# A change to a kernel

A Trainium2 kernel in raw Bass. Each change is traced through the code before it is run; then its result is given, and at the end why.

## The inputs

From the reference program:

~~~python
D_MODEL = 2048
BATCH = 1
SEQ = 256
DEPTH = 1
ATTN_HEAD_DIM = 128
ATTN_HEADS = D_MODEL // ATTN_HEAD_DIM
ATTN_WIDTH = ATTN_HEADS * ATTN_HEAD_DIM
MOBA_BLOCK = 256
MOBA_TOPK = 3
QUERY_CHUNK = 32
SSM_EXPAND = 2
SSM_INNER = SSM_EXPAND * D_MODEL
SSM_HEAD_DIM = 64
SSM_HEADS = SSM_INNER // SSM_HEAD_DIM
SSM_GROUPS = 8
SSM_STATE = 128
SSM_CONV = 4
SSM_CHUNK = 128
SSM_CONV_DIM = SSM_INNER + 2 * SSM_GROUPS * SSM_STATE
N_BRANCHES = 2
D_FF = 4 * D_MODEL
IN_SPLITS = (ATTN_WIDTH, ATTN_WIDTH, ATTN_WIDTH, SSM_INNER, SSM_CONV_DIM, SSM_HEADS, N_BRANCHES * D_MODEL)
IN_COLS = 3 * ATTN_WIDTH + SSM_INNER + SSM_CONV_DIM + SSM_HEADS + N_BRANCHES * D_MODEL
EPS = 1e-6
NEG_INF = -1e30
kernel_name = "hybrid_moba_ssd_gated_block"
_drawn_inputs = setup_inputs
def setup_inputs(seed: int = 0) -> dict:
    key = jax.random.key(seed)
    ks = jax.random.split(key, 18)
    f32 = jnp.float32
    def normal(k, shape, scale):
        return jax.random.normal(k, shape, f32) * scale
    x = normal(ks[0], (BATCH, SEQ, D_MODEL), 1.0)
    mix_norm_w = 1.0 + normal(ks[1], (DEPTH, D_MODEL), 0.02)
    w_in = normal(ks[2], (DEPTH, D_MODEL, IN_COLS), D_MODEL ** -0.5)
    q_norm_w = 1.0 + normal(ks[3], (DEPTH, ATTN_HEAD_DIM), 0.02)
    k_norm_w = 1.0 + normal(ks[4], (DEPTH, ATTN_HEAD_DIM), 0.02)
    conv_w = normal(ks[5], (DEPTH, SSM_CONV, SSM_CONV_DIM), SSM_CONV ** -0.5)
    conv_b = normal(ks[6], (DEPTH, SSM_CONV_DIM), 0.01)
    dt0 = jnp.exp(jax.random.uniform(ks[7], (DEPTH, SSM_HEADS), f32, math.log(1e-3), math.log(1e-1)))
    dt_bias = dt0 + jnp.log(-jnp.expm1(-dt0))
    a_log = jnp.log(jax.random.uniform(ks[8], (DEPTH, SSM_HEADS), f32, 1.0, 16.0))
    d_skip = 1.0 + normal(ks[9], (DEPTH, SSM_HEADS), 0.02)
    ssm_norm_w = 1.0 + normal(ks[10], (DEPTH, SSM_INNER), 0.02)
    w_attn_out = normal(ks[11], (DEPTH, ATTN_WIDTH, D_MODEL), ATTN_WIDTH ** -0.5)
    w_ssm_out = normal(ks[12], (DEPTH, SSM_INNER, D_MODEL), SSM_INNER ** -0.5)
    w_out = normal(ks[13], (DEPTH, D_MODEL, D_MODEL), D_MODEL ** -0.5)
    mlp_norm_w = 1.0 + normal(ks[14], (DEPTH, D_MODEL), 0.02)
    w_up = normal(ks[15], (DEPTH, D_MODEL, D_FF), D_MODEL ** -0.5)
    w_down = normal(ks[16], (DEPTH, D_FF, D_MODEL), D_FF ** -0.5)
    return {"x": x, "mix_norm_w": mix_norm_w, "w_in": w_in, "q_norm_w": q_norm_w, "k_norm_w": k_norm_w,
            "conv_w": conv_w, "conv_b": conv_b, "dt_bias": dt_bias, "a_log": a_log, "d_skip": d_skip,
            "ssm_norm_w": ssm_norm_w, "w_attn_out": w_attn_out, "w_ssm_out": w_ssm_out, "w_out": w_out,
            "mlp_norm_w": mlp_norm_w, "w_up": w_up, "w_down": w_down}
def setup_inputs(seed=0):
    import zlib
    import numpy as np
    out = dict(_drawn_inputs(seed))
    spreads = {}
    factors = {'mix_norm_w': 3.267,
     'q_norm_w': 8.0,
     'k_norm_w': 8.0,
     'conv_b': 7.886,
     'd_skip': 200.0,
     'ssm_norm_w': 16.128,
     'mlp_norm_w': 10.126}
    for name, (base, spread) in spreads.items():
        noise = np.random.default_rng([zlib.crc32(name.encode()), seed]).standard_normal(out[name].shape)
        drawn = base * np.exp(spread * noise) if base else spread * noise
        out[name] = __import__('jax').numpy.asarray(drawn.astype(out[name].dtype))
    for name, factor in factors.items():
        out[name] = (out[name] * factor).astype(out[name].dtype)
    return out
~~~

## The kernel

This version passes the check below. Parts that the changes do not touch are left out, as marked.

~~~python
import concourse.bass as bass
from concourse import mybir
from contextlib import ExitStack
D = 2048
T = 256
P = 128
NTOK = T // P
HD = 128
NH = D // HD
INNER = 2 * D
SHD = 64
SNH = INNER // SHD
GROUPS = 8
HG = SNH // GROUPS
# ... lines 15 to 17 left out
Q0, K0, V0 = 0, D, 2 * D
# ... lines 19 to 22 left out
COLS = 512
KT = D // P
UK = 2
US = KT // UK
SLOTS = 4
LEAD = 3
XLEAD = 2
B_QKV = 0
# ... lines 31 to 36 left out
def build(nc, x, mix_norm_w, w_in, q_norm_w, k_norm_w, conv_w, conv_b, dt_bias, a_log, d_skip, ssm_norm_w,
# ... lines 38 to 41 left out
    u16 = mybir.dt.uint16
# ... lines 43 to 45 left out
    x, w_in, w_attn_out, w_ssm_out = x[0], w_in[0], w_attn_out[0], w_ssm_out[0]
    w_out, w_up, w_down, out = w_out[0], w_up[0], w_down[0], out[0]
    ctx = ExitStack()
    with ctx:
        BASE = 16512
        KB = 1024
        at = {"RAW": 0, "HI": 16 * KB, "LO": 32 * KB, "A": 48 * KB, "B": 80 * KB, "C": 112 * KB, "D": 144 * KB,
              "E": 164 * KB, "W": 180 * KB}
        def sb(name, region, off, shape, dt=f32):
            return nc.alloc_sbuf_tensor_at(name, shape, dt, offset=BASE + at[region] + off)
        raw = [sb(f"raw{s}", "RAW", 4096 * s, [P, UK, COLS]) for s in range(SLOTS)]
        whi = [sb(f"whi{s}", "HI", 4096 * s, [P, UK, COLS], f32r) for s in range(SLOTS)]
        wlo = [sb(f"wlo{s}", "LO", 4096 * s, [P, UK, COLS], f32r) for s in range(SLOTS)]
        xT_hi = sb("xT_hi", "A", 0, [P, KT, T], f32r)
        xT_lo = sb("xT_lo", "A", 16 * KB, [P, KT, T], f32r)
# ... lines 61 to 67 left out
        q_st = sb("q_st", "C", 0, [P, NTOK, COLS])
        k_st = sb("k_st", "C", 4 * KB, [P, NTOK, COLS])
        v_st = sb("v_st", "C", 8 * KB, [P, NTOK, COLS])
        sq = sb("sq", "C", 12 * KB, [P, 8, HD])
        qT = sb("qT", "C", 16 * KB, [P, 4, T])
        kT = sb("kT", "C", 20 * KB, [P, 4, T])
        qk_half = sb("qk_half", "E", 0, [P, 2, NTOK, COLS], u16)
# ... lines 75 to 80 stand in the diff
        dist_i = sb("dist_i", "C", 24 * KB + 4608, [P, 3 * P], i32)
        p_half = sb("p_half", "C", 24 * KB + 4608, [P, 2, 3 * P], u16)
        p_tiles = sb("p_tiles", "C", 24 * KB + 6144, [P, 2, 3, P], u16)
        xs = sb("xs", "C", 0, [P, GROUPS, NTOK, GW])
        sT_hi = sb("sT_hi", "C", 0, [P, 2 * KT, T], f32r)
        fT_hi = sb("fT_hi", "C", 0, [P, KT, T], f32r)
        fT_lo = sb("fT_lo", "C", 16 * KB, [P, KT, T], f32r)
# ... lines 88 to 90 left out
        BT = sb("BT", "D", 0, [P, GROUPS, T])
        CT = sb("CT", "D", 8 * KB, [P, GROUPS, T])
        sgate = sb("sgate", "D", 0, [P, NTOK, D])
        x_in = sb("x_in", "E", 0, [P, NTOK, D])
# ... lines 95 to 106 left out
        M = sb("M", "W", 0, [P, HG, P])
# ... lines 108 to 117 left out
        y_half = [sb(f"y_half{i}", "W", 4 * KB * i, [P, 2, NTOK, GW], u16) for i in range(2)]
        y_tiles = [sb(f"y_tiles{i}", "W", 8 * KB + 4 * KB * i, [P, 2, NTOK * 4, P], u16) for i in range(2)]
# ... lines 120 to 136 left out
            t = sb(name, "W", woff[0], shape, dt)
# ... lines 138 to 143 left out
        NPAR = 306
        par = small("par", [P, NPAR])
        MIX_C, MLP_C, SSM_C, CB_C, QN_C, KN_C, CW_C = 0, 16, 32, 64, 112, 113, 114
# ... lines 147 to 160 left out
        acumT = sb("acumT", "W", 12 * KB, [P, T])
        arows = nc.dram_tensor("arows", [NTOK, GROUPS, HG, P], f32, kind="Internal").ap()
        dtd = small("dtd", [P, SNH])
        eac = small("eac", [P, SNH])
        cw = small("cw", [P, 4, 4])
        cb = small("cb", [P, 4])
        gss = small("gss", [P, 2])
        grs = small("grs", [P, 2])
        hss = small("hss", [P, NTOK, 4])
# ... lines 170 to 176 stand in the diff
            return 3 if (i, kk) == (0, 1) else X_BANK[i]
        ps = [ctx.enter_context(nc.psum_tensor(f"ps{i}", [P, 512], f32)) for i in range(8)]
        SETS = [(ps[0], ps[1]), (ps[2], ps[3]), (ps[4], ps[5])]
        def sem(name):
            return ctx.enter_context(nc.semaphore(name))
        raw_in = [sem(f"raw_in{s}") for s in range(SLOTS)]
# ... lines 183 to 185 left out
        hi_ready = sem("hi_ready")
        lo_ready = sem("lo_ready")
        unit_used = sem("unit_used")
        set_free = [sem(f"set_free{k}") for k in range(3)]
        x_loaded = [sem(f"x_loaded{c}") for c in range(5)]
# ... lines 191 to 194 left out
        const_step = sem("const_step")
        const_ready = sem("const_ready")
        mix_loaded = sem("mix_loaded")
        mix_T = sem("mix_T")
# ... lines 199 to 204 stand in the diff
        xT_hi_done = sem("xT_hi_done")
        xT_lo_done = sem("xT_lo_done")
        xsq_done = sem("xsq_done")
        xms_done = sem("xms_done")
# ... lines 209 to 217 left out
        dec_exp = sem("dec_exp")
        dt_ready = sem("dt_ready")
        mid_ready = sem("mid_ready")
        arows_stored = sem("arows_stored")
# ... lines 222 to 313 left out
        def fp(ap):
            return ap.bitcast(f32)
        def halves(ap):
            return ap.bitcast(u16).rearrange("p (n a) -> p a n", a=2)
# ... lines 318 to 330 left out
        def _(sp):
            def q_turn(g, a):
                sp.wait_ge(q_halved, g + 1)
                if g:
# ... lines 335 to 340 stand in the diff
                    sp.wait_ge(k_joined, g)
                sp.dma_start_transpose(k_tiles[:, a, :, :], qk_half[:, a, :, :].rearrange("p t n -> p (t n)")) \
                    .then_inc(k_turned, 16)
            def p_turn(n):
# ... lines 345 to 375 left out
            def x_turn(m, a):
# ... lines 377 to 379 left out
                src = x_half_last if m == 11 else x_half
# ... lines 381 to 400 left out
                    .then_inc(y_turned[G % 2], 16)
            def gate_turns(jb, s):
                if jb and s in (0, 1):
# ... lines 404 to 413 stand in the diff
                        r_turn(turn, s - US + 2)
                    if m is not None and s in (2, 3):
# ... lines 416 to 423 stand in the diff
                        k_turn(k, s - 3)
                    if gate is not None:
                        gate_turns(gate, s)
                    if conv is not None:
                        conv_turns(conv, s)
            sp.dma_start(prow[0:KT, 3, :], mix_norm_w[0].rearrange("(a b) -> a b", b=P)).then_inc(mix_loaded, 16)
            for kk in range(UK):
                sp.dma_start(raw[0][:, kk, :], w_in[kk * P:(kk + 1) * P, Q0:Q0 + COLS]) \
                    .then_inc((half_in, raw_in[0])[kk], 16)
            for s in range(1, SLOTS):
# ... lines 434 to 453 stand in the diff
                           probs=({1: 11}, {2: 12, 7: 13}, {4: 14}, {1: 15})[m] if m < 4 else None)
            def load_rows(n, g, c):
                if later(n):
                    sp.wait_ge(seg_raw, n)
                else:
                    sp.wait_ge(arows_stored, 32)
# ... lines 460 to 498 left out
        def _(pe):
            mm = nc.tensor.matmul
            def transpose(dst, src):
                return nc.tensor.transpose(dst, src, ident[:, :])
            def first_unit(hi, lo, between):
                for kk in range(UK):
                    pe.wait_ge(xT_lo_done, kk + 1)
                    pe.wait_ge((half_hi, hi_ready)[kk], 1)
# ... lines 507 to 511 left out
                    pe.wait_ge((half_lo, lo_ready)[kk], 1)
                    for t in range(NTOK):
                        last = mm(SETS[0][t][:, :], hi[:, kk, t * P:(t + 1) * P], wlo[0][:, kk, :], start=False,
                                  stop=False)
                last.then_inc(unit_used, 1)
            def second_unit(hi, lo):
                pe.wait_ge(xT_lo_done, 4)
                pe.wait_ge(hi_ready, 2)
                for t in range(NTOK):
                    for kk in range(UK):
                        for part in (hi, lo):
                            mm(SETS[0][t][:, :], part[:, UK + kk, t * P:(t + 1) * P], whi[1][:, kk, :], start=False,
                               stop=False)
                pe.wait_ge(lo_ready, 2)
                for t in range(NTOK):
                    for kk in range(UK):
# ... lines 528 to 533 stand in the diff
                for s in range(from_unit, US):
                    if ready:
                        ready(s)
                    pe.wait_ge(hi_ready, US * b + s + 1)
                    pe.wait_ge(lo_ready, US * b + s + 1)
                    sl = s % SLOTS
                    for t in range(NTOK):
                        for kk in range(UK):
                            kt = kt0 + s * UK + kk
                            dst = SETS[k][t][:, :]
                            xh = hi[:, kt, t * P:(t + 1) * P]
                            xl = lo[:, kt, t * P:(t + 1) * P]
                            mm(dst, xh, whi[sl][:, kk, :], start=(s == 0 and kk == 0), stop=False)
                            mm(dst, xh, wlo[sl][:, kk, :], start=False, stop=False)
                            last = mm(dst, xl, whi[sl][:, kk, :], start=False, stop=(s == US - 1 and kk == UK - 1))
                        if first and t == 0 and s == US - 1:
                            last.then_inc(first, 1)
                    last.then_inc(unit_used, 1)
                    for f in (after or {}).get(s, ()):
                        f()
            def keep_clock(n):
                for _ in range(n):
                    mm(ps[1][:, 0:P], blank[:, :], blank[:, :], start=True, stop=True)
            pe.wait_ge(blank_ready, 1)
            keep_clock(4)
            pe.wait_ge(const_ready, 1)
            pe.wait_ge(mix_loaded, 16)
            nc.tensor.transpose(ps[0][:, 0:KT], prow[0:KT, 3, :], ident[0:KT, 0:KT]).then_inc(mix_T, 1)
            def x_transposes(i):
# ... lines 563 to 570 stand in the diff
                        for t in range(NTOK):
                            kt = 2 * i + kk
                            last = transpose(ps[x_bank(i, kk)][:, kk * T + t * P:kk * T + (t + 1) * P],
                                             x_in[:, t, kt * P:(kt + 1) * P])
                        if i == 0 and kk == 0:
                            last.then_inc(x_T_first, 1)
                            keep_clock(3)
                    last.then_inc(x_T, 1)
# ... lines 579 to 604 left out
                def f():
                    if later(n):
                        pe.wait_ge(biased, n)
                    mm(ps[6][:, 0:T], qT[:, hh, P:T], kT[:, hh, :], start=True, stop=True)
                    mm(ps[6][:, T:T + P], qT[:, hh, 0:P], kT[:, hh, 0:P], start=True, stop=True).then_inc(scores, 1)
                return f
            def par_transposes():
                pe.wait_ge(par_loaded, 16 * 7)
                pe.wait_ge(xT_lo_done, 6)
                nc.tensor.transpose(ps[4][:, 0:CW_C - MLP_C], prow[0:CW_C - MLP_C, 0, :],
                                    ident[0:CW_C - MLP_C, 0:CW_C - MLP_C])
                for i in range(2):
                    last = nc.tensor.transpose(ps[4][:, 128 * (i + 1):128 * (i + 1) + 96], prow[0:96, 1 + i, :],
                                               ident[0:96, 0:96])
                last.then_inc(par_T, 1)
            def dt_matmuls():
# ... lines 621 to 625 left out
                for kt in range(1, KT):
                    last = mm(ps[6][:, 0:T], dtw_hl[:, kt, :], xT_hi[:, kt, :], start=False, stop=(kt == KT - 1))
                last.then_inc(dt_mm, 1)
            def dt_transposes():
                pe.wait_ge(dtT_ready, 1)
                for t in range(NTOK):
                    last = transpose(ps[7][:, t * P:(t + 1) * P], dtT[:, t * P:(t + 1) * P])
                last.then_inc(dt_back, 1)
            def decay_matmuls():
                pe.wait_ge(dt_ready, 1)
# ... lines 636 to 640 left out
                for c in range(NTOK):
                    last = mm(ps[6][0:SNH, T + c * P:T + (c + 1) * P], la[:, c, :], tri_mid[:, :], start=True,
                              stop=True)
                last.then_inc(dec_mm, 1)
            pe.wait_ge(mix_ready, 1)
            first_unit(xT_hi, xT_lo, x_transposes(1))
# ... lines 647 to 658 stand in the diff
                stream(B_QKV + 3 * g, 0, g, xT_hi, xT_lo, after=a[0])
                stream(B_QKV + 3 * g + 1, 1, g, xT_hi, xT_lo, after=a[1])
                stream(B_QKV + 3 * g + 2, 2, g, xT_hi, xT_lo, after=a[2])
            qkv_group(1)
# ... lines 663 to 681 left out
            def ssd_y(n, c, g):
                def f():
# ... lines 684 to 687 left out
                    for hh in range(HG):
                        last = mm(ps[6][:, hh * SHD:(hh + 1) * SHD], M[:, hh, :], xf[:, hh, :], start=True,
                                  stop=True)
                    last.then_inc(y_mm, 1)
# ... lines 692 to 716 left out
            def m_transposes():
                pe.wait_ge(m_ready, 4)
                for c in range(4):
                    for t in range(NTOK):
                        o = (c % 2) * T + t * P
                        last = transpose(ps[4 + c // 2][:, o:o + P], m_st[:, t, c * P:(c + 1) * P])
# ... lines 723 to 731 left out
            def h_transposes(j):
                def f():
# ... lines 734 to 737 left out
                    for c in range(4):
                        for t in range(NTOK):
                            o = (c % 2) * T + t * P
                            last = transpose(ps[ba + c // 2][:, o:o + P],
# ... lines 742 to 775 left out
        def _(act):
# ... lines 777 to 792 left out
            def block_done(b):
                act.wait_ge(unit_used, US * b + US)
# ... lines 795 to 801 left out
            A(par[:, 0:KT], ps[0][:, 0:KT], ACT.Copy).then_inc(mix_ready, 1)
            act.wait_ge(mix_ready, 1)
            def x_hi(i):
                def f(kks=(0, 1)):
                    if i or 1 in kks:
                        act.wait_ge(x_T, i + 1)
                    else:
                        act.wait_ge(x_T_first, 1)
                    for kk in kks:
                        kt = 2 * i + kk
                        A(xT_hi[:, kt, :], ps[x_bank(i, kk)][:, kk * T:(kk + 1) * T], ACT.Copy,
                          scale=par[:, MIX_C + kt:MIX_C + kt + 1]).then_inc(xT_hi_done, 1)
                return f
            x_hi(0)((0,))
            act.wait_ge(half_in, 16)
            A(whi[0][:, 0, :], raw[0][:, 0, :], ACT.Copy).then_inc(half_hi, 1)
            x_hi(0)((1,))
            act.wait_ge(raw_in[0], 16)
            A(whi[0][:, 1, :], raw[0][:, 1, :], ACT.Copy).then_inc(hi_ready, 1)
# ... lines 821 to 826 stand in the diff
            def dtw_round():
                act.wait_ge(dtw_loaded, 16)
                A(dtw_hl[:, :, 0:SNH], dtw[:, :, :], ACT.Copy).then_inc(dtw_hi_done, 1)
            def par_copy():
                act.wait_ge(par_T, 1)
                A(par[:, MLP_C:CW_C], ps[4][:, 0:CW_C - MLP_C], ACT.Copy)
                A(par[:, CW_C:CW_C + 96], ps[4][:, 128:224], ACT.Copy)
# ... lines 834 to 843 stand in the diff
                return f
            def evac_v(g):
                def f():
                    block_done(B_QKV + 3 * g + 2)
                    if later(g):
                        act.wait_ge(pv, 4 * g)
                    A(v_st[:, 0, :], SETS[2][0][:, :], ACT.Copy, scale=rstd1[:, 0:1])
                    A(v_st[:, 1, :], SETS[2][1][:, :], ACT.Copy, scale=rstd1[:, 1:2]).then_inc(set_free[2], 1)
                return f
            def q_halve(g):
                def f():
                    act.wait_ge(qk_normed, 2 * g + 1)
                    if later(g):
                        act.wait_ge(k_turned, 32 * g)
                    A(qk_half[:, :, :, :].rearrange("p a t n -> p a (t n)"),
                      halves(q_st[:, :, :].rearrange("p t n -> p (t n)")), ACT.Copy).then_inc(q_halved, 1)
                return f
            def copy_qT(g):
                def f():
                    act.wait_ge(q_joined, g + 1)
                    act.wait_ge(const_ready, 2)
                    if later(g):
                        act.wait_ge(scores, 4 * g)
                    A(qT[:, :, :], qk_both[:, :, :], ACT.Copy, scale=par[:, QN_C:QN_C + 1]).then_inc(qT_ready, 1)
                return f
            def k_halve(g):
                def f():
                    act.wait_ge(qk_normed, 2 * g + 2)
                    act.wait_ge(q_turned, 32 * g + 32)
                    A(qk_half[:, :, :, :].rearrange("p a t n -> p a (t n)"),
                      halves(k_st[:, :, :].rearrange("p t n -> p (t n)")), ACT.Copy).then_inc(k_halved, 1)
                return f
            def copy_kT(g):
                def f():
                    act.wait_ge(k_joined, g + 1)
                    if later(g):
                        act.wait_ge(scores, 4 * g)
                    A(kT[:, :, :], qk_both[:, :, :], ACT.Copy, scale=par[:, KN_C:KN_C + 1]).then_inc(kT_ready, 1)
# ... lines 882 to 892 left out
                def f():
                    act.wait_ge(normed, 2 * n + 2)
                    if later(n):
                        act.wait_ge(p_turned, 16 * n)
                    A(p_half[:, :, :], halves(prob[:, :]), ACT.Copy).then_inc(p_halved, 1)
                return f
            def at_hi(n):
                def f():
                    act.wait_ge(pv, n + 1)
                    A(aT_hi[:, bass.ds(n, 1), :].rearrange("p a t -> p (a t)"), ps[7][:, 0:T], ACT.Copy) \
                        .then_inc(aT_hi_done, 1)
# ... lines 904 to 914 left out
            def dt_chain():
# ... lines 916 to 922 left out
                A(dts[3][:, :, :], dts[2][:, :, :], ACT.Exp).then_inc(dt_s, 1)
                act.wait_ge(dt_v, 5)
                A(dts[5][:, :, :], dts[4][:, :, :], ACT.Ln).then_inc(dt_s, 1)
                act.wait_ge(row_loaded, 48)
                A(alog[:, :], alog[:, :], ACT.Exp).then_inc(dt_s, 1)
            def dtT_copy():
                act.wait_ge(dt_mm, 1)
                A(dtT[:, :], ps[6][:, 0:T], ACT.Copy).then_inc(dtT_ready, 1)
            def dec_chain():
                act.wait_ge(dec_mm, 1)
                A(acum[:, :, :].rearrange("p c h -> p (c h)"), ps[6][:, 2 * SNH:4 * SNH], ACT.Copy)
                A(acumT[0:SNH, :], ps[6][0:SNH, T:2 * T], ACT.Copy)
                A(dtd[:, :], ps[6][:, 0:SNH], ACT.Exp)
                A(eac[:, :], ps[6][:, SNH:2 * SNH], ACT.Exp).then_inc(dec_exp, 1)
# ... lines 937 to 946 stand in the diff
                steps(B_QKV + 3 * g, add(a[0], 7, evac_qk(g, 0, q_st)))
                add(a[1], 5, q_halve(g))
                steps(B_QKV + 3 * g + 1, add(a[1], 7, evac_qk(g, 1, k_st)))
                add(a[2], 4, k_halve(g))
                add(a[2], 5, copy_qT(g))
                steps(B_QKV + 3 * g + 2, add(a[2], 7, evac_v(g)))
# ... lines 953 to 955 left out
            def conv_evac(m, k):
                def f():
                    block_done(B_CONV + m)
                    if later(m):
                        act.wait_ge(c_halved, m)
                    A(c_st[:, 0, :], SETS[k][0][:, :], ACT.Copy, scale=rstd1[:, 0:1])
                    A(c_st[:, 1, :], SETS[k][1][:, :], ACT.Copy, scale=rstd1[:, 1:2]).then_inc(set_free[k], 1)
                return f
            def c_halve(m, k, staged):
                def f():
                    act.wait_ge(set_free[k], staged)
                    if later(m):
                        act.wait_ge(c_turned, 32 * m)
                    A(c_half[:, :, :, :].rearrange("p a t n -> p a (t n)"),
                      halves(c_st[:, :, :].rearrange("p t n -> p (t n)")), ACT.Copy).then_inc(c_halved, 1)
# ... lines 971 to 985 left out
                def f():
                    act.wait_ge(c_tap, 12 * m + 12)
                    A(dst, cacc[:, :, :], ACT.Silu).then_inc(c_silu, 1)
                return f
            def x_halve(m):
                def f():
# ... lines 992 to 996 left out
                    dst = x_half_last if isinstance(m, int) and m == 11 else x_half
# ... lines 998 to 1000 left out
            def conv_work(j, k, staged, more=None):
                d = dict(more or {})
                add(d, 0, c_halve(j - 1, 1 - k, staged))
                if not (isinstance(j, int) and j < 2):
                    dst = cacc[:, :, :]
                    if isinstance(j, int) and j < 6:
                        dst = (BT, CT)[(j - 2) // 2][:, 4 * (j % 2):4 * (j % 2) + 4, :]
# ... lines 1008 to 1022 left out
                def f():
                    act.wait_ge(seg_done, n + 1)
                    A(M[:, :, :], M[:, :, :], ACT.Exp).then_inc(dec_done, 1)
# ... lines 1026 to 1036 left out
                def f():
                    block_done(b)
                    for t in range(NTOK):
                        i = A(merged[:, t, bass.ds(j * COLS, COLS)], SETS[1][t][:, :], ACT.Sigmoid,
                              scale=rstd1[:, t:t + 1])
                    i.then_inc(set_free[1], 1)
# ... lines 1043 to 1070 left out
                def f():
                    block_done(b)
                    for t in range(NTOK):
                        i = A(sgate[:, t, bass.ds(j * COLS, COLS)], SETS[k][t][:, :], ACT.Sigmoid,
                              scale=rstd1[:, t:t + 1])
                    i.then_inc(set_free[k], 1)
# ... lines 1077 to 1089 left out
                def f():
                    act.wait_ge(y_joined, G + 1)
                    for c in range(4):
                        kt = 4 * G + c
                        A(sT_hi[:, kt, :], yT[:, c, :], ACT.Copy,
                          scale=par[:, SSM_C + kt:SSM_C + kt + 1]).then_inc(sT_hi_done, 1)
# ... lines 1096 to 1113 left out
                def f():
                    act.wait_ge(m_ready, j + 1)
                    if later(j):
                        act.wait_ge(m_turned, 32 * j)
                    A(m_half[:, :, :, :].rearrange("p a t n -> p a (t n)"),
                      halves(m_st[:, :, :].rearrange("p t n -> p (t n)")), ACT.Copy).then_inc(m_halved, 1)
                return f
            def g_hi(j):
                def f():
                    act.wait_ge(m_joined, j + 1)
                    A(gT_hi[:, bass.ds(4 * j, 4), :], mT[:, :, :], ACT.Copy).then_inc(gT_hi_done, 1)
# ... lines 1125 to 1138 left out
                def f():
                    act.wait_ge(set_free[j % 2], 25 + j // 2)
                    act.wait_ge(h_sq, 2 * j)
                    for t in range(NTOK):
                        A(zs[:, t, :], h[:, t, j * COLS:(j + 1) * COLS], ACT.Square,
                          accum_out=hss[:, t, j:j + 1]).then_inc(h_sq, 1)
# ... lines 1145 to 1157 left out
                def f():
                    act.wait_ge(h_joined, j + 1)
                    for c in range(4):
                        kt = 4 * j + c
                        A(hT_hi[:, kt, :], mT[:, c, :], ACT.Copy,
                          scale=par[:, MLP_C + kt:MLP_C + kt + 1]).then_inc(hT_hi_done, 1)
                return f
            def h_hi(j):
                def f():
                    act.wait_ge(h_T, j - 1)
                    ba = 6 if j % 2 == 0 else 4
                    for c in range(4):
                        kt = 4 * j + c
                        A(hT_hi[:, kt, :], ps[ba + c // 2][:, (c % 2) * T:(c % 2 + 1) * T], ACT.Copy,
                          scale=par[:, MLP_C + kt:MLP_C + kt + 1]).then_inc(hT_hi_done, 1)
# ... lines 1173 to 1189 left out
                def f():
                    act.wait_ge(r_ready, n + 1)
                    if later(n):
                        act.wait_ge(r_turned, 32 * n)
                    A(r_half[:, :, :, :].rearrange("p a t n -> p a (t n)"),
                      halves(r_st[:, :, :].rearrange("p t n -> p (t n)")), ACT.Copy).then_inc(r_halved, 1)
                return f
            def f_hi(n, u):
                def f():
                    act.wait_ge(f_joined, n + 1)
                    A(fT_hi[:, 4 * u:4 * u + 4, :], f_st[:, :, :], ACT.Copy).then_inc(fT_hi_done, 1)
# ... lines 1201 to 1219 left out
        def _(dve):
            V = nc.vector
            def split(b, s):
                if s >= US:
                    b, s = b + 1, s - US
                dve.wait_ge(hi_ready, US * b + s + 1)
                V.tensor_tensor(wlo[s % SLOTS][:, :, :], raw[s % SLOTS][:, :, :], fp(whi[s % SLOTS][:, :, :]),
                                ALU.subtract).then_inc(lo_ready, 1)
# ... lines 1228 to 1235 left out
            def block_done(b):
                dve.wait_ge(unit_used, US * b + US)
            V.memset(blank[:, :], 0.0).then_inc(blank_ready, 1)
            dve.wait_ge(mix_ready, 1)
            def x_lo(i):
                def f(kks=(0, 1)):
                    for kk in kks:
                        kt = 2 * i + kk
                        dve.wait_ge(xT_hi_done, 2 * i + 2 if i else kk + 1)
                        V.scalar_tensor_tensor(xT_lo[:, kt, :], ps[x_bank(i, kk)][:, kk * T:(kk + 1) * T],
                                               par[:, MIX_C + kt:MIX_C + kt + 1], fp(xT_hi[:, kt, :]), ALU.mult,
                                               ALU.subtract).then_inc(xT_lo_done, 1)
# ... lines 1248 to 1250 left out
            V.tensor_tensor(wlo[0][:, 0, :], raw[0][:, 0, :], fp(whi[0][:, 0, :]), ALU.subtract).then_inc(half_lo, 1)
            x_lo(0)((1,))
            dve.wait_ge(hi_ready, 1)
            V.tensor_tensor(wlo[0][:, 1, :], raw[0][:, 1, :], fp(whi[0][:, 1, :]), ALU.subtract).then_inc(lo_ready, 1)
            x_lo(1)()
            for i in range(1, LEAD):
                split(0, i)
            def dtw_rest():
# ... lines 1259 to 1264 stand in the diff
            dtc = [0]
            def link(ins):
                dtc[0] += 1
                ins.then_inc(dt_v, 1)
                return dtc[0]
            def dt_chain():
# ... lines 1271 to 1301 left out
            def dec_chain():
                dve.wait_ge(dec_exp, 1)
                V.tensor_tensor(dtd[:, :], dtd[:, :], dt_[:, 0, :], ALU.mult).then_inc(dt_ready, 1)
            def qk_sums(g, i):
# ... lines 1306 to 1314 left out
            def qk_norm(g, i, st):
                def f():
                    n = 2 * g + i
                    dve.wait_ge(qk_rstd, n + 1)
                    v = st[:, :, :].rearrange("p t (h d) -> p (t h) d", d=HD)
                    V.tensor_tensor(v, v, over(rqk[:, :], 2, HD), ALU.mult).then_inc(qk_normed, 1)
                return f
            def q_join(g):
# ... lines 1323 to 1331 left out
            def k_join(g):
# ... lines 1333 to 1358 left out
            def at_norm(n):
                def f():
# ... lines 1361 to 1363 left out
                    V.tensor_scalar(prob[:, 0:T], prob[:, 0:T], pinv[:, 0:1], None, ALU.mult).then_inc(normed, 1)
# ... lines 1365 to 1367 left out
            def p_join(n):
                def f():
# ... lines 1370 to 1374 left out
                    V.tensor_copy(halves(probT[:, :])[:, :, 0:P], p_tiles[:, :, 2, :]).then_inc(probT_ready, 1)
                return f
            def at_lo(n):
                def f():
                    dve.wait_ge(aT_hi_done, n + 1)
                    V.tensor_tensor(aT_lo[:, bass.ds(n, 1), :].rearrange("p a t -> p (a t)"), ps[7][:, 0:T],
                                    fp(aT_hi[:, bass.ds(n, 1), :].rearrange("p a t -> p (a t)")),
                                    ALU.subtract).then_inc(aT_lo_done, 1)
# ... lines 1383 to 1392 left out
                    put(5 * hh + 2, at_norm(n0 + hh))
                    put(5 * hh + 8, at_lo(n0 + hh))
                return a
# ... lines 1396 to 1404 stand in the diff
                add(a[1], 3, qk_norm(g, 0, q_st))
                add(a[2], 1, qk_sums(g, 1))
                add(a[2], 3, qk_norm(g, 1, k_st))
                add(a[2], 4, q_join(g))
                add(a[2], 7, k_join(g))
# ... lines 1410 to 1424 left out
            def conv_taps(m, half):
                def f():
                    n0 = 12 * m + 6 * half
                    dve.wait_ge(c_first, 2 * m + half + 1)
                    for tp in range(3):
                        for cc in range(2):
# ... lines 1431 to 1434 left out
                            V.scalar_tensor_tensor(cacc[:, c, sh:T], cx[:, c, 0:T - sh], cw[:, 2 - tp, c:c + 1], cacc[:, c, sh:T],
                                                   ALU.mult, ALU.add).then_inc(c_tap, 1)
# ... lines 1437 to 1483 left out
                def f():
                    dve.wait_ge(cbm_done, n + 1)
                    dve.wait_ge(dec_done, n + 1)
                    V.tensor_tensor(M[:, :, :], M[:, :, :], over(cbm[:, :], 1, HG), ALU.mult) \
                        .then_inc(M_ready, 1)
# ... lines 1489 to 1504 left out
                def f():
                    for t in range(NTOK):
                        dve.wait_ge(z_sig, 2 * g + 2)
                        i = V.scalar_tensor_tensor(zs[:, t, :], SETS[0][t][:, :], rstd1[:, t:t + 1], zs[:, t, :],
                                                   ALU.mult, ALU.mult)
                    i.then_inc(set_free[0], 1)
                return f
            def y_gated(g, k):
                def f():
                    dve.wait_ge(y_done, g + 1)
                    dve.wait_ge(set_free[0], 11 + g)
                    v = xs[:, bass.ds(g, 1), :, :].rearrange("p a t n -> p (a t) n")
                    V.tensor_tensor(v, v, zs[:, :, :], ALU.mult).then_inc(yz_done, 1)
# ... lines 1518 to 1571 left out
                def f():
                    for c in range(4):
                        kt = 4 * G + c
                        dve.wait_ge(sT_hi_done, kt + 1)
                        V.scalar_tensor_tensor(sT_lo[:, kt, :], yT[:, c, :], par[:, SSM_C + kt:SSM_C + kt + 1],
                                               fp(sT_hi[:, kt, :]), ALU.mult, ALU.subtract).then_inc(sT_lo_done, 1)
# ... lines 1578 to 1606 left out
                def f():
                    dve.wait_ge(gT_hi_done, j + 1)
                    V.tensor_tensor(gT_lo[:, bass.ds(4 * j, 4), :], mT[:, :, :], fp(gT_hi[:, bass.ds(4 * j, 4), :]),
                                    ALU.subtract).then_inc(gT_lo_done, 1)
# ... lines 1611 to 1642 left out
                def f():
                    for c in range(4):
                        kt = 4 * j + c
                        dve.wait_ge(hT_hi_done, H_DONE[j] + c + 1)
                        V.scalar_tensor_tensor(hT_lo[:, kt, :], mT[:, c, :], par[:, MLP_C + kt:MLP_C + kt + 1],
                                               fp(hT_hi[:, kt, :]), ALU.mult, ALU.subtract).then_inc(hT_lo_done, 1)
# ... lines 1649 to 1670 left out
                def f():
                    dve.wait_ge(set_free[1], 28 + 4 * q)
                    V.tensor_tensor(r_st[:, :, :], r_st[:, :, :], r_st[:, :, :], ALU.mult).then_inc(r_ready, 1)
# ... lines 1674 to 1685 left out
                def f():
                    dve.wait_ge(fT_hi_done, n + 1)
                    V.tensor_tensor(fT_lo[:, 4 * u:4 * u + 4, :], f_st[:, :, :], fp(fT_hi[:, 4 * u:4 * u + 4, :]),
                                    ALU.subtract).then_inc(fT_lo_done, 1)
# ... lines 1690 to 1726 left out
        def _(pool):
            G = nc.gpsimd
# ... lines 1729 to 1752 left out
            def load_params():
# ... lines 1754 to 1758 left out
                    pool.dma_start(prow[r:r + n, 0, :], w.rearrange("(a b) -> a b", b=P)).then_inc(par_loaded, 16)
                for i in range(2):
                    pool.dma_start(prow[0:96, 1 + i, :],
                                  conv_w[0, 2 * i:2 * i + 2, :].rearrange("k (a b) -> (k a) b", b=P)) \
# ... lines 1763 to 1769 stand in the diff
            pool.wait_ge(par_ready, 1)
            G.tensor_scalar(par[:, QN_C:QN_C + 1], par[:, QN_C:QN_C + 1], HD ** -0.5, None, ALU.mult) \
                .then_inc(const_ready, 1)
            def qk_work(g, i, st):
# ... lines 1774 to 1776 left out
                    pool.wait_ge(qk_sum, n)
                v = st[:, :, :].rearrange("p t (h d) -> p (t h) d", d=HD)
                G.tensor_tensor(sq[:, :, :], v, v, ALU.mult).then_inc(qk_sq, 1)
                pool.wait_ge(qk_ms, n + 1)
# ... lines 1781 to 1787 stand in the diff
                qk_work(g, 0, q_st)
                qk_work(g, 1, k_st)
            def conv_par(m, cb_):
                if later(m):
                    pool.wait_ge(c_tap, 12 * m)
                G.tensor_copy(cb[:, :], par[:, bass.ds(CB_C + 4 * cb_, 4)])
# ... lines 1794 to 1821 left out
            pool.wait_ge(dt_ready, 2)
            pool.wait_ge(arows_stored, 32)
# ... lines 1824 to 1864 left out
~~~

## The check

Each version is built for the chip and then run in the instruction-level simulator with its race detector on. The run must end, and the outputs must be finite and agree with the reference within bounds. A version can fail by a data race, a semaphore race, a deadlock, NaN or inf, wrong values, a read of memory that it has not written, or a refusal by the build. The simulator fills memory that was never written with NaN and refuses most reads of bytes that still belong to an earlier tile.

## Change 1, to the kernel above

~~~diff
--- before.py
+++ after.py
@@ -75,6 +75,9 @@
         q_tiles = sb("q_tiles", "E", 4 * KB, [P, 2, NTOK * 4, P], u16)
         k_tiles = sb("k_tiles", "E", 12 * KB, [P, 2, NTOK * 4, P], u16)
         qk_both = sb("qk_both", "E", 8 * KB, [P, 4, T])
+        x2_half = [sb(f"x2_half{c}", "B", 16 * KB + 4 * KB * c, [P, 2, NTOK, COLS], u16) for c in range(2)]
+        x2_tiles = [sb(f"x2_tiles{c}", "B", 24 * KB + 4 * KB * c, [P, 2, NTOK * 4, P], u16) for c in range(2)]
+        x2_st = [sb(f"x2_st{c}", "C", 16 * KB + 4 * KB * c, [P, 4, T]) for c in range(2)]
         prob = sb("prob", "C", 24 * KB, [P, 3 * P])
         probT = sb("probT", "C", 24 * KB + 1536, [P, 3 * P])
         dist = sb("dist", "C", 24 * KB + 3072, [P, 3 * P])
@@ -170,7 +173,7 @@
         hs2 = small("hs2", [P, 2])
         rstd2 = small("rstd2", [P, 2])
         assert BASE + at["W"] + woff[0] <= 229344, (woff[0], 229344 - BASE - at["W"])
-        dts = [sb(f"dts{i}", "C", 12 * KB + 512 * i, [P, NTOK, SNH]) for i in range(8)]
+        dts = [sb(f"dts{i}", "W", 14 * KB + 512 * i, [P, NTOK, SNH]) for i in range(8)]
         xjunk = [sb(f"xjunk{t}", "B", 8 * KB * t, [P, D]) for t in range(NTOK)]
         X_BANK = [6, 7, 4, 5, 2, 3, 6, 7]
         def x_bank(i, kk):
@@ -199,6 +202,9 @@
         mix_ready = sem("mix_ready")
         par_T = sem("par_T")
         par_ready = sem("par_ready")
+        x2_halved = sem("x2_halved")
+        x2_turned = sem("x2_turned")
+        x2_joined = sem("x2_joined")
         x_first = sem("x_first")
         x_T_first = sem("x_T_first")
         x_T = sem("x_T")
@@ -335,6 +341,11 @@
                     sp.wait_ge(q_joined, g)
                 sp.dma_start_transpose(q_tiles[:, a, :, :], qk_half[:, a, :, :].rearrange("p t n -> p (t n)")) \
                     .then_inc(q_turned, 16)
+            def x2_turn(c):
+                sp.wait_ge(x2_halved, c + 1)
+                for a in range(2):
+                    sp.dma_start_transpose(x2_tiles[c][:, a, :, :], x2_half[c][:, a, :, :].rearrange("p t n -> p (t n)")) \
+                        .then_inc(x2_turned, 16)
             def k_turn(g, a):
                 sp.wait_ge(k_halved, g + 1)
                 if g:
@@ -404,10 +415,13 @@
                     y_turn(2 * jb - 2, s)
                 if jb and s in (4, 5):
                     y_turn(2 * jb - 1, s - 4)
-            def load_block(b, w, row0, col0, gate=None, turn=None, conv=None, q=None, k=None, probs=None, m=None, h=None):
+            def load_block(b, w, row0, col0, gate=None, turn=None, conv=None, q=None, k=None, probs=None, col4=None, x2=None, m=None, h=None):
                 for s in range(SLOTS if isinstance(b, int) and b == 0 else 0, US):
                     sp.wait_ge(lo_ready, US * b + s - SLOTS + 1)
-                    src = w[bass.ds(row0 + s * UK * P, UK * P), bass.ds(col0, COLS)]
+                    if col4 is not None and s >= US // 2:
+                        src = w[bass.ds(row0 + (s - US // 2) * UK * P, UK * P), bass.ds(col4, COLS)]
+                    else:
+                        src = w[bass.ds(row0 + s * UK * P, UK * P), bass.ds(col0, COLS)]
                     sp.dma_start(raw[s % SLOTS][:, :, :], src.rearrange("(k p) n -> p k n", p=P)) \
                         .then_inc(raw_in[s % SLOTS], 16)
                     if turn is not None and s >= US - 2:
@@ -416,8 +430,10 @@
                         m_turn(m, s - 2)
                     if h is not None and s in (2, 3):
                         h_turn(h, s - 2)
-                    if q is not None and s >= US - 2:
-                        q_turn(q, s - US + 2)
+                    if x2 and s in x2:
+                        x2_turn(x2[s])
+                    if q is not None and s in q[1]:
+                        q_turn(q[0], q[1][s])
                     if probs and s in probs:
                         p_turn(probs[s])
                     if k is not None and s in (3, 4):
@@ -434,20 +450,23 @@
                 sp.dma_start(raw[s][:, :, :],
                              w_in[s * UK * P:(s + 1) * UK * P, Q0:Q0 + COLS].rearrange("(k p) n -> p k n", p=P)) \
                     .then_inc(raw_in[s], 16)
-                sp.dma_start(x_in[:, :, s * COLS:(s + 1) * COLS],
-                             x[:, s * COLS:(s + 1) * COLS].rearrange("(t p) n -> p t n", p=P)) \
-                    .then_inc(x_loaded[s + 1], 16)
-            load_block(B_QKV, w_in, 0, Q0)
-            load_block(B_QKV + 1, w_in, 0, K0)
-            load_block(B_QKV + 2, w_in, 0, V0, q=0)
-            sp.wait_ge(dec_exp, 1)
-            for c in range(NTOK):
-                sp.dma_start(arows[c, :, :, :].rearrange("g h l -> (g h) l"), acumT[0:SNH, c * P:(c + 1) * P]) \
-                    .then_inc(arows_stored, 16)
+                for c in ((1,), (), (2, 3))[s - 1]:
+                    sp.dma_start(x_in[:, :, c * COLS:(c + 1) * COLS],
+                                 x[:, c * COLS:(c + 1) * COLS].rearrange("(t p) n -> p t n", p=P)) \
+                        .then_inc(x_loaded[c + 1], 16)
+            load_block(B_QKV, w_in, 0, Q0, col4=K0)
+            load_block(B_QKV + 1, w_in, D // 2, Q0, col4=K0, x2={1: 0, 3: 1})
+            load_block(B_QKV + 2, w_in, 0, V0, q=(0, {7: 0}))
             for g in range(1, 4):
-                load_block(B_QKV + 3 * g, w_in, 0, Q0 + g * COLS, k=g - 1, probs={1: 4 * g - 5} if g > 1 else None)
+                load_block(B_QKV + 3 * g, w_in, 0, Q0 + g * COLS, k=g - 1, probs={1: 4 * g - 5} if g > 1 else None,
+                           q=None if g > 1 else (0, {0: 1}))
+                if g == 1:
+                    sp.wait_ge(dec_exp, 1)
+                    for c in range(NTOK):
+                        sp.dma_start(arows[c, :, :, :].rearrange("g h l -> (g h) l"), acumT[0:SNH, c * P:(c + 1) * P]) \
+                            .then_inc(arows_stored, 16)
                 load_block(B_QKV + 3 * g + 1, w_in, 0, K0 + g * COLS, probs={2: 4 * g - 4, 7: 4 * g - 3})
-                load_block(B_QKV + 3 * g + 2, w_in, 0, V0 + g * COLS, q=g, probs={4: 4 * g - 2})
+                load_block(B_QKV + 3 * g + 2, w_in, 0, V0 + g * COLS, q=(g, {6: 0, 7: 1}), probs={4: 4 * g - 2})
             for m in range(12):
                 load_block(B_CONV + m, w_in, 0, XBC0 + (INNER + m * COLS if m < 4 else (m - 4) * COLS), conv=m,
                            k=None if m else 3,
@@ -528,6 +547,23 @@
                         last = mm(SETS[0][t][:, :], hi[:, UK + kk, t * P:(t + 1) * P], wlo[1][:, kk, :], start=False,
                                   stop=False)
                 last.then_inc(unit_used, 1)
+            def half_stream(b, s0, k, kt0, after=None, from_unit=0):
+                for s in range(s0 + from_unit, s0 + US // 2):
+                    pe.wait_ge(xT_lo_done, kt0 + (s - s0) * UK + 2)
+                    pe.wait_ge(hi_ready, US * b + s + 1)
+                    pe.wait_ge(lo_ready, US * b + s + 1)
+                    for t in range(NTOK):
+                        for kk in range(UK):
+                            kt = kt0 + (s - s0) * UK + kk
+                            dst = SETS[k][t][:, :]
+                            xh = xT_hi[:, kt, t * P:(t + 1) * P]
+                            xl = xT_lo[:, kt, t * P:(t + 1) * P]
+                            mm(dst, xh, whi[s % SLOTS][:, kk, :], start=(kt == 0), stop=False)
+                            mm(dst, xh, wlo[s % SLOTS][:, kk, :], start=False, stop=False)
+                            last = mm(dst, xl, whi[s % SLOTS][:, kk, :], start=False, stop=(kt == KT - 1))
+                    last.then_inc(unit_used, 1)
+                    for f in (after or {}).get(s, ()):
+                        f()
             def stream(b, k, uses, hi, lo, kt0=0, ready=None, after=None, first=None, from_unit=0):
                 if later(uses):
                     pe.wait_ge(set_free[k], uses)
@@ -563,8 +599,6 @@
                 def f():
                     if i:
                         pe.wait_ge(x_loaded[i if i < 2 else i // 2 + 1], 16)
-                    if i >= 5:
-                        pe.wait_ge(xT_lo_done, 2 * max(i - 5, 1))
                     for kk in range(2):
                         if i == 0:
                             pe.wait_ge((x_first, x_loaded[0])[kk], 16)
@@ -647,12 +681,12 @@
             x_transposes(XLEAD)()
             second_unit(xT_hi, xT_lo)
             x_transposes(XLEAD + 1)()
-            a = {s: [x_transposes(XLEAD + s)] for s in range(2, US - XLEAD)}
-            a[6] = [par_transposes]
-            stream(B_QKV, 0, 0, xT_hi, xT_lo, ready=lambda s: pe.wait_ge(xT_lo_done, 2 * s + 2), after=a, from_unit=2)
-            stream(B_QKV + 1, 1, 0, xT_hi, xT_lo, after={0: [dt_matmuls], 1: [dt_transposes]})
+            half_stream(B_QKV, 0, 0, 0, from_unit=2)
+            half_stream(B_QKV, 4, 1, 0, after={6: [par_transposes]})
+            half_stream(B_QKV + 1, 0, 0, KT // 2)
+            half_stream(B_QKV + 1, 4, 1, KT // 2, after={4: [dt_matmuls], 5: [dt_transposes]})
             pe.wait_ge(par_ready, 1)
-            stream(B_QKV + 2, 2, 0, xT_hi, xT_lo, after={1: [decay_matmuls]})
+            stream(B_QKV + 2, 2, 0, xT_hi, xT_lo, after={5: [decay_matmuls]})
             pe.wait_ge(dec_exp, 1)
             def qkv_group(g):
                 a = attention(g - 1)
@@ -821,6 +855,21 @@
             x_hi(1)()
             for i in range(1, LEAD):
                 split(0, i)
+            def x2_halve(c):
+                def f():
+                    act.wait_ge(x_loaded[3 + c], 16)
+                    A(x2_half[c][:, :, :, :],
+                      x_in[:, :, (2 + c) * COLS:(3 + c) * COLS].bitcast(u16).rearrange("p t (n a) -> p a t n", a=2),
+                      ACT.Copy).then_inc(x2_halved, 1)
+                return f
+            def x2_hi(c):
+                def f():
+                    act.wait_ge(x2_joined, c + 1)
+                    for j in range(4):
+                        kt = KT // 2 + 4 * c + j
+                        A(xT_hi[:, kt, :], x2_st[c][:, j, :], ACT.Copy,
+                          scale=par[:, MIX_C + kt:MIX_C + kt + 1]).then_inc(xT_hi_done, 1)
+                return f
             def x_squares():
                 for t in range(NTOK):
                     A(xjunk[t][:, :], x_in[:, t, :], ACT.Square, accum_out=xss[:, t:t + 1]).then_inc(xsq_done, 1)
@@ -834,10 +883,11 @@
                 A(par[:, CW_C + 96:NPAR], ps[4][:, 256:352], ACT.Copy).then_inc(par_ready, 1)
             def evac_qk(g, i, st):
                 def f():
-                    block_done(B_QKV + 3 * g + i)
                     if isinstance(g, int) and g == 0:
+                        act.wait_ge(unit_used, 12 + 4 * i)
                         act.wait_ge(rstd1_ready, 1)
                     else:
+                        block_done(B_QKV + 3 * g + i)
                         act.wait_ge((q_halved, k_halved)[i], g)
                     A(st[:, 0, :], SETS[i][0][:, :], ACT.Copy, scale=rstd1[:, 0:1])
                     A(st[:, 1, :], SETS[i][1][:, :], ACT.Copy, scale=rstd1[:, 1:2]).then_inc(set_free[i], 1)
@@ -937,10 +987,11 @@
             def add(d, step, f):
                 d.setdefault(step, []).append(f)
                 return d
-            w = {5: [dtw_round], 6: [x_squares], 7: [par_copy, evac_qk(0, 0, q_st)]}
-            steps(B_QKV, w, early={s: [x_hi(XLEAD + s)] for s in range(US - XLEAD)})
-            steps(B_QKV + 1, {1: [dtT_copy], 2: [dt_chain], 6: [q_halve(0)], 7: [evac_qk(0, 1, k_st)]})
-            steps(B_QKV + 2, {1: [dec_chain], 4: [k_halve(0)], 5: [copy_qT(0)], 7: [evac_v(0)]})
+            w = {1: [x2_halve(0)], 2: [x2_halve(1)], 4: [x_squares], 5: [dtw_round], 6: [x2_hi(0)], 7: [par_copy]}
+            steps(B_QKV, w, early={s: [x_hi(XLEAD + s)] for s in range(2)})
+            steps(B_QKV + 1, {0: [x2_hi(1)], 3: [evac_qk(0, 0, q_st)], 5: [dtT_copy], 6: [dt_chain],
+                              7: [evac_qk(0, 1, k_st)]})
+            steps(B_QKV + 2, {0: [q_halve(0)], 4: [k_halve(0)], 5: [copy_qT(0)], 6: [dec_chain], 7: [evac_v(0)]})
             def qkv_group(g):
                 a = attention(4 * g - 4)
                 add(a[0], 0, copy_kT(g - 1))
@@ -1259,6 +1310,22 @@
                 dve.wait_ge(dtw_hi_done, 1)
                 V.tensor_tensor(dtw_hl[:, :, SNH:2 * SNH], dtw[:, :, :], fp(dtw_hl[:, :, 0:SNH]), ALU.subtract) \
                     .then_inc(dtw_lo_done, 1)
+            def x2_join(c):
+                def f():
+                    dve.wait_ge(x2_turned, 32 * c + 32)
+                    for a in range(2):
+                        i = V.tensor_copy(halves(x2_st[c][:, :, :].rearrange("p c t -> p (c t)"))[:, a, :],
+                                          x2_tiles[c][:, a, :, :].rearrange("p (t c) l -> p c t l", t=NTOK))
+                    i.then_inc(x2_joined, 1)
+                return f
+            def x2_lo(c):
+                def f():
+                    for j in range(4):
+                        kt = KT // 2 + 4 * c + j
+                        dve.wait_ge(xT_hi_done, kt + 1)
+                        V.scalar_tensor_tensor(xT_lo[:, kt, :], x2_st[c][:, j, :], par[:, MIX_C + kt:MIX_C + kt + 1],
+                                               fp(xT_hi[:, kt, :]), ALU.mult, ALU.subtract).then_inc(xT_lo_done, 1)
+                return f
             def x_mean():
                 dve.wait_ge(xsq_done, 2)
                 V.tensor_scalar(xss[:, :], xss[:, :], 1.0 / D, EPS, ALU.mult, ALU.add).then_inc(xms_done, 1)
@@ -1396,9 +1463,10 @@
             def add(d, step, f):
                 d.setdefault(step, []).append(f)
                 return d
-            steps(B_QKV, {5: [dtw_rest], 6: [x_mean]}, early={s: [x_lo(XLEAD + s)] for s in range(US - XLEAD)})
-            steps(B_QKV + 1, {2: [dt_chain], 4: [qk_sums(0, 0)], 5: [qk_norm(0, 0, q_st)]})
-            steps(B_QKV + 2, {1: [qk_sums(0, 1)], 2: [dec_chain], 3: [qk_norm(0, 1, k_st), q_join(0)], 7: [k_join(0)]})
+            steps(B_QKV, {5: [x2_join(0), dtw_rest], 6: [x2_lo(0), x_mean], 7: [x2_join(1)]},
+                  early={s: [x_lo(XLEAD + s)] for s in range(2)})
+            steps(B_QKV + 1, {0: [x2_lo(1)], 5: [qk_sums(0, 0)], 6: [dt_chain], 7: [qk_norm(0, 0, q_st)]})
+            steps(B_QKV + 2, {1: [qk_sums(0, 1)], 3: [qk_norm(0, 1, k_st)], 4: [q_join(0)], 7: [k_join(0), dec_chain]})
             def qkv_group(g):
                 a = attention(4 * g - 4, g - 1)
                 add(a[1], 1, qk_sums(g, 0))
@@ -1763,7 +1831,7 @@
                         .then_inc(par_loaded, 16)
                 for w, dst in ((dt_bias, dbias), (a_log, alog), (d_skip, dskip)):
                     pool.dma_start(dst[:, :], w[0].partition_broadcast(P)).then_inc(row_loaded, 16)
-            pool.wait_ge(x_T, 5)
+            pool.wait_ge(x_T, 4)
             load_params()
             pool.wait_ge(xms_done, 1)
             G.tensor_tensor(rstd1[:, :], xss[:, :], neghalf[:, 0:2], ALU.pow).then_inc(rstd1_ready, 1)
@@ -1781,7 +1849,6 @@
                 if later(n):
                     pool.wait_ge(qk_normed, n)
                 G.tensor_tensor(rqk[:, :], ssum[:, :], neghalf[:, :], ALU.pow).then_inc(qk_rstd, 1)
-            pool.wait_ge(dt_ready, 1)
             qk_work(0, 0, q_st)
             qk_work(0, 1, k_st)
             with pool.Fori(1, 4) as g:
~~~

### Trace

1. Diff in order.
 - New buffers: `x2_half[c]` at B 16/20 KB, `x2_tiles[c]` at B 24/28 KB, `x2_st[c]` at C 16/20 KB, 4 KB each.
 - `dts` moves from C 12 KB to W 14 KB.
 - New semaphores: `x2_halved`, `x2_turned`, `x2_joined`.
 - SP: new `x2_turn(c)`; `load_block` gains `col4` and `x2`, and `q` becomes a pair. The x chunks are loaded at s=1 (chunk 1) and s=3 (chunks 2, 3). Blocks 0 and 1 each carry half of K for Q and K columns. The arows store moves into g=1, and q turns move to other steps.
 - PE: `half_stream` feeds sets 0 and 1 alternately. The `xT_lo_done` wait for i>=5 goes, and only x_transposes 0 to 3 remain.
 - ACT: `x2_halve`, `x2_hi`, and `evac_qk(0,i)` waiting for `unit_used` 12+4i.
 - DVE: `x2_join`, `x2_lo`, new step tables.
 - Pool: `x_T` wait 5 becomes 4; the `dt_ready` 1 wait goes.

2. Space. `x2_half` is 2*2*512*2 = 4096 bytes, and `x2_tiles` is 2*8*128*2 = 4096. B runs from 80 to 112 KB, so both pairs fit, and `xjunk` covers B 0 to 16 KB only. `x2_st` is 4*256*4 = 4096 and shares bytes with `qT` and `kT`. `dts` covers W 14 to 18 KB; `acumT` is W 12 to 13 KB. The start of `woff` and other B and W tenants are in left-out lines.

3. x chunks. Chunk c increments `x_loaded[c + 1]`. `x2_halve(c)` waits on `x_loaded[3 + c]` and reads columns `(2 + c) * COLS`, so c=0 reads chunk 2 under `x_loaded[3]`, and c=1 chunk 3 under `x_loaded[4]`. x_transposes 2 and 3 both take `x_loaded[2]`, chunk 1. `x_squares` at ACT step 4 follows both halvings and `x_T` 4, so every chunk has landed.

4. Columns and K rows. Block 0 units 0..3 load rows 0..1023 of Q0, units 4..7 the same rows of K0. Block 1 begins at row 1024, with the same split. PE uses kt 0..7 into set 0, kt 0..7 into set 1, kt 8..15 into set 0, kt 8..15 into set 1. `start=(kt == 0)` opens each bank of set 1 once, those of set 0 being opened in `first_unit`, and `stop=(kt == KT - 1)` ends each; the banks differ between sets. After block 1 unit 3 `unit_used` is 12, after unit 7 it is 16, which matches `12 + 4 * i`.

5. PSUM reuse. Could set 1 (ps2, ps3) strike the x transpose of (0,1) in bank 3? The first set 1 unit waits `xT_lo_done` >= 2, after both readers of that bank. `par_transposes` writes ps[4], used by i=2, and waits `xT_lo_done` 6, which covers i=0,1,2. Bank 5 (i=3) is not touched there.

6. Does the new path deadlock? For unit 9 SP waits `lo_ready` >= 6, loads, then turns c=0 once `x2_halved` is 1 (ACT block 0 step 1). For unit 11 it waits `lo_ready` >= 8, loads, then turns c=1. DVE joins c=0 at block 0 step 5 and c=1 at step 7. With `LEAD = 3`, units 1 and 2 are split up front, and the step tables imply splitting unit s+3 around step s (that loop is left out). By step 5 at least units 0..7 are split, so `lo_ready` is 8 or 9 and both SP waits can be met. `x2_hi(0)` at ACT step 6 and `x2_hi(1)` at block 1 step 0 then follow. PE units 8..11 need `xT_lo_done` 10..16, supplied by `x2_lo(0)` and `x2_lo(1)`, both earlier than ACT's `evac_qk(0, 0)` at step 3. No cycle appears.

7. What does each value of `x2_turned` mean? `x2_turn(c)` issues two transposes, each `.then_inc(x2_turned, 16)`. `x2_join(0)` waits for 32 and `x2_join(1)` for 64. The sum 32 proves that c=0 has landed only if neither c=1 transpose can add before both c=0 transposes have added their full 16. What holds c=1 back on SP?
 - `x2_halved` >= 2: ACT reaches it at block 0 step 2. `x2_halve(1)` waits only on `x_loaded[4]`, since it has its own buffer.
 - `lo_ready` >= 7 and 8 for units 10 and 11: from step 6, met before DVE reaches `x2_join(0)`.
 - Nothing waits on `x2_joined` or `x2_turned`.
 So c=1 can be issued while c=0 is in flight, before DVE has passed its wait.

8. Does the shared queue rescue it? All four transposes are issued from SP. The Trainium skill's page "DMA: Bandwidth & Descriptors" states that completion is not FIFO per issuing engine, that a DMA's increment arrives as separate engine contributions, and that two DMAs in flight on one semaphore can meet a wait before the earlier one has landed. For example, 24 increments from c=0 and 8 from c=1 make 32 while part of `x2_tiles[0]` is still unwritten. `x2_join(0)` would then copy those bytes.

9. Comparison with neighbouring transfers, in printed lines. `q_turn` waits `q_joined` g before the next pair. `q_halve` waits `k_turned` 32*g and the p halving waits `p_turned` 16*n. `y_turned[G % 2]` alternates two semaphores. Each closes the very case that `x2_turned` leaves open. `x2_join(1)` at 64 is sound, as that is the full total.

10. Remaining places. `copy_qT` overwrites `x2_st[0]` after `q_joined` 1, which DVE posts after `x2_lo(0)`; `copy_kT` overwrites `x2_st[1]` after `k_joined` 1, later still. `q_halve(0)` overwrites x_in bytes after ACT's own reads and after PE's transposes, via `x_T`. `q_join(0)` at block 2 step 4 needs the second q turn, after load 24, which waits `lo_ready` 21; DVE has at least 23. `k_turn` follows loads 27 and 28 (24, 25), and `k_join(0)` at step 7 has at least 26. The `dec_exp` wait on SP sits after load 31; ACT's `dec_chain` at block 2 step 6 needs no later unit. Pool's `sq` (C 12 to 16 KB) no longer meets `dts`, so the dropped `dt_ready` wait leaves no visible conflict.

11. Weighing. The schedule closes without a cycle, and the K split and evacuation counts agree. The certain structural fault is the wait `x2_turned` >= 32, which increments of either chunk's transposes can meet. The dependent read of `x2_tiles[0]` is a data race by the same gap, but the ambiguous wait is met first. The forecast is that the semaphore check reports `x2_turned`; the main doubt is unseen code and how the detector treats transfers of one queue.

Verdict before the run: it fails with a semaphore race (chance of passing: 15 in 100).

### Result

The version failed with a semaphore race.

~~~text
SemaphoreRace: DVE (I-13402) waits for semaphore $130 x2_turned >= 32, which can be met by SP (I-206) (incremented it to 16), SP (I-207) (incremented it to 32) and also by SP (I-213) (incremented it to 48), SP (I-214) (incremented it to 64): on hardware the wait may pass after either.
~~~

## Trying a fix

Step 7 found this fault: semaphore $130 x2_turned reaches 32 from SP I-206 and I-207, but I-213 and I-214 may contribute before DVE I-13402 passes. Each chunk needs its own count; separate semaphores supply it without holding back SP, and the second join also waits for 32.

~~~diff
--- before.py
+++ after.py
@@ -204,5 +204,5 @@
         par_ready = sem("par_ready")
         x2_halved = sem("x2_halved")
-        x2_turned = sem("x2_turned")
+        x2_turned = [sem(f"x2_turned{c}") for c in range(2)]
         x2_joined = sem("x2_joined")
         x_first = sem("x_first")
@@ -346,5 +346,5 @@
                 for a in range(2):
                     sp.dma_start_transpose(x2_tiles[c][:, a, :, :], x2_half[c][:, a, :, :].rearrange("p t n -> p (t n)")) \
-                        .then_inc(x2_turned, 16)
+                        .then_inc(x2_turned[c], 16)
             def k_turn(g, a):
                 sp.wait_ge(k_halved, g + 1)
@@ -1313,5 +1313,5 @@
             def x2_join(c):
                 def f():
-                    dve.wait_ge(x2_turned, 32 * c + 32)
+                    dve.wait_ge(x2_turned[c], 32)
                     for a in range(2):
                         i = V.tensor_copy(halves(x2_st[c][:, :, :].rearrange("p c t -> p (c t)"))[:, a, :],
~~~

Each semaphore now receives exactly two increments of 16, both from its own chunk, so 32 proves that both of its transposes have landed. No new wait enters the schedule. One more semaphore is taken, likely within the limit. The main risk is a fault that the first one hid, such as dts at W 14 KB or the x2 buffers in B overlapping a tensor from a left-out line. A pass is likelier than not. Chance of passing: 77 in 100.

The patched version passed the check.

The run confirms the repair under the check; the patched version was not run on a chip. It cures the fault: one semaphore per chunk, each awaited at its full total, adds no wait, so both pairs may still be in flight together. The change's schedule is kept, at the price of one more semaphore. The overlap with left-out B or W tenants that the forecast feared did not show. The printed lines show no second place to mend.

## Why change 1 failed

The deciding rule is the Trainium skill's, on its DMA page: completion is not FIFO per issuing engine, and a DMA's increment is made of separate engine contributions. Before the change these lines had no such wait: chunks 2 and 3 were transposed on PE and counted by `x_T`, and matmuls complete in program order. By the same page a chip would be exposed as well, as `x2_join(0)` could copy `x2_tiles[0]` before it has fully landed.

The trace in hindsight. The forecast of the trace was right. Step 7 decided it, by listing the waits between the two pairs on SP and finding none tied to `x2_joined` or `x2_turned`; step 8 supplied the ordering rule. Recounted and holding: units 9 and 11 wait for `lo_ready` 6 and 8, units 8 to 11 need `xT_lo_done` 10 to 16, and 64 is the full total for `x2_join(1)`. Step 6 rests on the left-out `steps` loop, and step 9's claim that the neighbours close the case rests partly on left-out joins and `y_turn` waits. The early read of `x2_tiles[0]` in step 11 belongs to the same gap, and the patched version closes it too. Its pass also settles, for the simulator, the doubts about deadlock, B and W tenants and the removed `dt_ready` wait.

To carry over. When a change issues a second set of DMAs on a semaphore whose earlier partial total another engine waits for, look for an ordering, by a wait on the issuing engine or through other engines, that holds the second set until the first total has been reached or the wait for it has passed; sharing one issuing queue does not supply it. Where no such ordering exists, a semaphore for each set cures the fault without adding a wait.
